# Layer-1 norm homes and pair positions, attention output rounding moved to ScalarE, gated merge summed in PSUM, and one more peeled FFN body

A Trainium2 kernel in raw Bass, reviewed for correctness before it was run.

## The reference

~~~python
import math
import jax, jax.numpy as jnp
from jax import lax
import numpy as np
D_MODEL = 1024
BATCH = 1
SEQ = 256
DEPTH = 2
GRID_W = 64
CTX_LEN = 256
HEAD_DIM = 64
MIX_WIDTH = D_MODEL
FOURIER_GROUPS = 4
FOURIER_WIDTH = MIX_WIDTH // 4
FOURIER_GROUP_DIM = FOURIER_WIDTH // FOURIER_GROUPS
GQA_HEADS = (MIX_WIDTH // 2) // HEAD_DIM
GQA_KV_HEADS = GQA_HEADS // 4
NA_HEADS = (MIX_WIDTH // 4) // HEAD_DIM
NA_WIN_H = 8
NA_WIN_W = 16
Q_BLOCK = 128
ROPE_THETA = 10000.0
ROPE_PAIRS_PER_AXIS = HEAD_DIM // 4
D_FF = 256 * math.ceil(8 * D_MODEL / 3 / 256)
N_BRANCHES = 3
N_MOD = 9
EPS = 1e-6
GQA_Q_WIDTH = GQA_HEADS * HEAD_DIM
GQA_KV_WIDTH = GQA_KV_HEADS * HEAD_DIM
NA_WIDTH = NA_HEADS * HEAD_DIM
PROJ_SPLITS = tuple(int(v) for v in np.cumsum([FOURIER_WIDTH, GQA_Q_WIDTH, GQA_KV_WIDTH, GQA_KV_WIDTH, NA_WIDTH, NA_WIDTH, NA_WIDTH]))
IN_PROJ_WIDTH = PROJ_SPLITS[-1] + N_BRANCHES * D_MODEL
kernel_name = "hybrid_gated_mixer_dit_block"
def rms_norm(x, gain):
    xf = x.astype(jnp.float32)
    y = xf * lax.rsqrt(jnp.mean(xf * xf, axis=-1, keepdims=True) + EPS)
    return (y * gain.astype(jnp.float32)).astype(x.dtype)
def modulate(u, shift, scale):
    return u * (1 + scale) + shift
def swiglu(u, w_in, w_out):
    a, g = jnp.split(u @ w_in, 2, axis=-1)
    return (jax.nn.silu(g) * a) @ w_out
def heads(t, n):
    return t.reshape(t.shape[0], t.shape[1], n, HEAD_DIM)
def axial_rope_tables(seq_len):
    t = jnp.arange(seq_len)
    row = (t // GRID_W).astype(jnp.float32)
    col = (t % GRID_W).astype(jnp.float32)
    freqs = ROPE_THETA ** (-jnp.arange(ROPE_PAIRS_PER_AXIS, dtype=jnp.float32) / ROPE_PAIRS_PER_AXIS)
    ang = jnp.concatenate([row[:, None] * freqs, col[:, None] * freqs], axis=-1)
    return jnp.cos(ang), jnp.sin(ang)
def apply_rope(x, cos, sin):
    xf = x.astype(jnp.float32).reshape(*x.shape[:-1], HEAD_DIM // 2, 2)
    x0, x1 = xf[..., 0], xf[..., 1]
    c, s = cos[None, :, None, :], sin[None, :, None, :]
    out = jnp.stack([x0 * c - x1 * s, x0 * s + x1 * c], axis=-1)
    return out.reshape(x.shape).astype(x.dtype)
def fourier_mix(u):
    b, t, _ = u.shape
    ug = u.astype(jnp.float32).reshape(b, t, FOURIER_GROUPS, FOURIER_GROUP_DIM)
    y = jnp.fft.fft2(ug, axes=(1, 3), norm="ortho").real
    return y.reshape(b, t, FOURIER_WIDTH).astype(u.dtype)
def gqa_attend(q, k, v):
    b, t, h, hd = q.shape
    kvh = k.shape[2]
    qg = q.reshape(b, t, kvh, h // kvh, hd)
    s = jnp.einsum("btkgd,blkd->bkgtl", qg, k).astype(jnp.float32) * (hd ** -0.5)
    p = jax.nn.softmax(s, axis=-1).astype(v.dtype)
    o = jnp.einsum("bkgtl,blkd->btkgd", p, v)
    return o.reshape(b, t, h * hd)
def gqa_latent(q, k_all, v_all):
    b, s, h, hd = q.shape
    qb = jnp.moveaxis(q.reshape(b, s // Q_BLOCK, Q_BLOCK, h, hd), 1, 0)
    out = lax.map(lambda blk: gqa_attend(blk, k_all, v_all), qb)
    return jnp.moveaxis(out, 0, 1).reshape(b, s, h * hd)
def neighbourhood_attention(q, k, v, k_ctx, v_ctx, rpb):
    b, s, nh, hd = q.shape
    rows = s // GRID_W
    kh = min(NA_WIN_H, rows)
    qg = jnp.moveaxis(q.reshape(b, rows, GRID_W, nh, hd), 1, 0)
    kg = k.reshape(b, rows, GRID_W, nh, hd)
    vg = v.reshape(b, rows, GRID_W, nh, hd)
    col = jnp.arange(GRID_W)
    cs = jnp.clip(col - NA_WIN_W // 2, 0, GRID_W - NA_WIN_W)
    band = (col[None, :] >= cs[:, None]) & (col[None, :] < cs[:, None] + NA_WIN_W)
    dc = jnp.clip(col[None, :] - col[:, None], -(NA_WIN_W - 1), NA_WIN_W - 1) + NA_WIN_W - 1
    scale = hd ** -0.5
    def row_block(args):
        q_row, r = args
        rs = jnp.clip(r - kh // 2, 0, rows - kh)
        k_blk = lax.dynamic_slice_in_dim(kg, rs, kh, axis=1)
        v_blk = lax.dynamic_slice_in_dim(vg, rs, kh, axis=1)
        dr = rs + jnp.arange(kh) - r + NA_WIN_H - 1
        bias = rpb[:, dr[:, None, None], dc[None, :, :]]
        bias = jnp.transpose(bias, (0, 2, 1, 3)).astype(jnp.float32)
        s_loc = jnp.einsum("bqhd,bikhd->bhqik", q_row, k_blk).astype(jnp.float32) * scale + bias[None]
        s_loc = jnp.where(band[:, None, :], s_loc, -jnp.inf).reshape(b, nh, GRID_W, kh * GRID_W)
        s_ctx = jnp.einsum("bqhd,bjhd->bhqj", q_row, k_ctx).astype(jnp.float32) * scale
        p = jax.nn.softmax(jnp.concatenate([s_loc, s_ctx], axis=-1), axis=-1).astype(v.dtype)
        p_loc = p[..., : kh * GRID_W].reshape(b, nh, GRID_W, kh, GRID_W)
        p_ctx = p[..., kh * GRID_W:]
        return (jnp.einsum("bhqik,bikhd->bqhd", p_loc, v_blk)
                + jnp.einsum("bhqj,bjhd->bqhd", p_ctx, v_ctx))
    out = lax.map(row_block, (qg, jnp.arange(rows)))
    return jnp.moveaxis(out, 0, 1).reshape(b, s, nh * hd)
def gated_merge(gate_logits, y_f, y_g, y_n):
    g_f, g_g, g_n = jnp.split(jax.nn.sigmoid(gate_logits), N_BRANCHES, axis=-1)
    return g_f * y_f + g_g * y_g + g_n * y_n
def token_mixer(ux, uh, w_in, q_norm, k_norm, na_rpb, w_fourier, w_gqa_out, w_na_out, w_o, cos, sin, ctx_out):
    fx, gqx, gkx, gvx, nqx, nkx, nvx, gatex = jnp.split(ux @ w_in, PROJ_SPLITS, axis=-1)
    fh, gqh, gkh, gvh, nqh, nkh, nvh, gateh = jnp.split(uh @ w_in, PROJ_SPLITS, axis=-1)
    gk_h = rms_norm(heads(gkh, GQA_KV_HEADS), k_norm)
    gv_h = heads(gvh, GQA_KV_HEADS)
    nk_h = heads(nkh, NA_HEADS)
    nv_h = heads(nvh, NA_HEADS)
    y_f = fourier_mix(fx) @ w_fourier
    q = apply_rope(rms_norm(heads(gqx, GQA_HEADS), q_norm), cos, sin)
    k = apply_rope(rms_norm(heads(gkx, GQA_KV_HEADS), k_norm), cos, sin)
    v = heads(gvx, GQA_KV_HEADS)
    y_g = gqa_latent(q, jnp.concatenate([gk_h, k], axis=1), jnp.concatenate([gv_h, v], axis=1)) @ w_gqa_out
    y_n = neighbourhood_attention(heads(nqx, NA_HEADS), heads(nkx, NA_HEADS), heads(nvx, NA_HEADS), nk_h, nv_h, na_rpb) @ w_na_out
    yx = gated_merge(gatex, y_f, y_g, y_n) @ w_o
    if not ctx_out:
        return yx, None
    y_fh = fourier_mix(fh) @ w_fourier
    y_gh = gqa_attend(rms_norm(heads(gqh, GQA_HEADS), q_norm), gk_h, gv_h) @ w_gqa_out
    y_nh = gqa_attend(heads(nqh, NA_HEADS), nk_h, nv_h) @ w_na_out
    yh = gated_merge(gateh, y_fh, y_gh, y_nh) @ w_o
    return yx, yh
def setup_inputs(seed: int = 0) -> dict:
    key = jax.random.key(seed)
    ks = jax.random.split(key, 24)
    f32 = jnp.float32
    L, D = DEPTH, D_MODEL
    def w(k, shape, fan_in, gain=1.0):
        return (gain * fan_in ** -0.5) * jax.random.normal(k, shape, f32)
    def g(k, shape):
        return 1.0 + 0.02 * jax.random.normal(k, shape, f32)
    return {
        "x": jax.random.normal(ks[0], (BATCH, SEQ, D), f32),
        "c": jax.random.normal(ks[1], (BATCH, D), f32),
        "ctx": jax.random.normal(ks[2], (BATCH, CTX_LEN, D), f32),
        "c_ctx": jax.random.normal(ks[3], (D,), f32),
        "mod_w": w(ks[4], (L, D, N_MOD * D), D, 0.5),
        "mod_b": 0.01 * jax.random.normal(ks[5], (L, N_MOD * D), f32),
        "norm_ffn1": g(ks[6], (L, D)),
        "ffn1_w_in": w(ks[7], (L, D, 2 * D_FF), D),
        "ffn1_w_out": w(ks[8], (L, D_FF, D), D_FF),
        "norm_mix": g(ks[9], (L, D)),
        "w_in": w(ks[10], (L, D, IN_PROJ_WIDTH), D),
        "q_norm": g(ks[11], (L, HEAD_DIM)),
        "k_norm": g(ks[12], (L, HEAD_DIM)),
        "na_rpb": 0.1 * jax.random.normal(ks[13], (L, NA_HEADS, 2 * NA_WIN_H - 1, 2 * NA_WIN_W - 1), f32),
        "w_fourier": w(ks[14], (L, FOURIER_WIDTH, D), FOURIER_WIDTH),
        "w_gqa_out": w(ks[15], (L, GQA_Q_WIDTH, D), GQA_Q_WIDTH),
        "w_na_out": w(ks[16], (L, NA_WIDTH, D), NA_WIDTH),
        "w_o": w(ks[17], (L, D, D), D),
        "norm_ffn2": g(ks[18], (L, D)),
        "ffn2_w_in": w(ks[19], (L, D, 2 * D_FF), D),
        "ffn2_w_out": w(ks[20], (L, D_FF, D), D_FF),
        "final_norm": g(ks[21], (D,)),
    }
def reference(x, c, ctx, c_ctx, mod_w, mod_b, norm_ffn1, ffn1_w_in, ffn1_w_out, norm_mix, w_in, q_norm, k_norm, na_rpb, w_fourier, w_gqa_out, w_na_out, w_o, norm_ffn2, ffn2_w_in, ffn2_w_out, final_norm):
    cos, sin = axial_rope_tables(x.shape[1])
    h = ctx
    for l in range(DEPTH):
        last = l == DEPTH - 1
        mx = jnp.split((jax.nn.silu(c) @ mod_w[l] + mod_b[l])[:, None, :], N_MOD, axis=-1)
        mh = jnp.split((jax.nn.silu(c_ctx) @ mod_w[l] + mod_b[l])[None, None, :], N_MOD, axis=-1)
        x = x + 0.5 * mx[2] * swiglu(modulate(rms_norm(x, norm_ffn1[l]), mx[0], mx[1]), ffn1_w_in[l], ffn1_w_out[l])
        h = h + 0.5 * mh[2] * swiglu(modulate(rms_norm(h, norm_ffn1[l]), mh[0], mh[1]), ffn1_w_in[l], ffn1_w_out[l])
        ux = modulate(rms_norm(x, norm_mix[l]), mx[3], mx[4])
        uh = modulate(rms_norm(h, norm_mix[l]), mh[3], mh[4])
        yx, yh = token_mixer(ux, uh, w_in[l], q_norm[l], k_norm[l], na_rpb[l], w_fourier[l], w_gqa_out[l], w_na_out[l], w_o[l], cos, sin, not last)
        x = x + mx[5] * yx
        x = x + 0.5 * mx[8] * swiglu(modulate(rms_norm(x, norm_ffn2[l]), mx[6], mx[7]), ffn2_w_in[l], ffn2_w_out[l])
        if not last:
            h = h + mh[5] * yh
            h = h + 0.5 * mh[8] * swiglu(modulate(rms_norm(h, norm_ffn2[l]), mh[6], mh[7]), ffn2_w_in[l], ffn2_w_out[l])
    return rms_norm(x, final_norm)
_drawn_inputs = setup_inputs
def setup_inputs(seed=0):
    import zlib
    import numpy as np
    out = dict(_drawn_inputs(seed))
    spreads = {}
    factors = {'mod_b': 5.071,
     'norm_ffn1': 8.0,
     'norm_mix': 8.0,
     'q_norm': 8.0,
     'k_norm': 8.0,
     'na_rpb': 8.0,
     'norm_ffn2': 8.0,
     'final_norm': 2.756}
    for name, (base, spread) in spreads.items():
        noise = np.random.default_rng([zlib.crc32(name.encode()), seed]).standard_normal(out[name].shape)
        drawn = base * np.exp(spread * noise) if base else spread * noise
        out[name] = __import__('jax').numpy.asarray(drawn.astype(out[name].dtype))
    for name, factor in factors.items():
        out[name] = (out[name] * factor).astype(out[name].dtype)
    return out
~~~

## The kernel before

This version passed the check below.

Parts that the change does not touch are left out, as marked.

~~~python
from contextlib import ExitStack
import numpy as np
import concourse.bass as bass
from concourse import mybir
F32 = mybir.dt.float32
F32R = mybir.dt.float32r
ALU = mybir.AluOpType
ACT = mybir.ActivationFunctionType
AX_X = mybir.AxisListType.X
P = 128
D = 1024
DC = D // P
SEQ = 256
CTX = 256
TOK = SEQ + CTX
TT = SEQ // P
DEPTH = 2
GRID_W = 64
ROWS = SEQ // GRID_W
HD = 64
KV_HEADS = 2
GQA_CHUNKS = 4
NA_HEADS = 4
WIN_H, WIN_W = 8, 16
D_FF = 2816
FH = D_FF // P // 2
FW = 256
FG = 64
N_MOD = 9
MODC = N_MOD * DC
EPS = 1e-6
COL_F, COL_Q, COL_K, COL_V = 0, 256, 768, 896
COL_NQ, COL_NK, COL_NV, COL_GATE = 1024, 1280, 1536, 1792
MG = 512
MK = 4
MGC = MG // P
N_START = 4
RING = 4
LO_SPLIT = 4
U_GAP = 16
V_MODB, V_N1, V_NM, V_N2, V_FIN, V_C, V_CC, V_QN, V_KN, V_ROWS = 0, 72, 80, 88, 96, 104, 112, 120, 121, 122
class Phase:
    def __init__(self, plan, steps, kd, w=None):
# ... lines 44 to 49 left out
        plan["g"] += steps * self.nu
    def at(self, j, c, i=0, per=0):
        q = self.nu * c + j
        slot = (self.g0 + q) % RING
# ... lines 54 to 58 left out
def build(nc, t, out):
    ctx = ExitStack()
    sem = {}
    def S(name):
        if name not in sem:
            sem[name] = ctx.enter_context(nc.semaphore(name))
        return sem[name]
    def place(st, name, shape, dt=F32):
        return st.enter_context(nc.sbuf_tensor(name, shape, dt))
    def sb(name, shape, dt=F32):
        return place(ctx, name, shape, dt)
    HEAD = ([("k", COL_K), ("q", 0)] + [("f", COL_F + P * c) for c in range(2)] + [("q", c) for c in range(1, GQA_CHUNKS)]
            + [("v", COL_V)] + [("nk", COL_NK + P * c) for c in range(2)] + [("nq", COL_NQ + P * c) for c in range(2)]
            + [("nv", COL_NV + P * c) for c in range(2)])
    QK = [0, 1, 4, 5, 6]
    ROWS_BANK = [0, 1, 2, 3, 5, 0, 1, 2]
    FILL0 = 8
    plan = {"g": 0, "loaded": [0] * RING}
    FFN_IN, FFN_OUT = [8, 8], [6, 5]
# ... lines 78 to 92 left out
    def head_bank(l, idx):
        return ROWS_BANK[idx] if by_token(l) else idx % 4
    def late_tokens(l):
        return SEQ if l == DEPTH - 1 else TOK
    def norm_tokens(k):
        return TOK if k < 5 else SEQ
    BG_PARTS = {(0, 1): {("in", 0): 5, ("out", 0): 4, ("in", 1): 5, ("out", 1): 2}, (0, 2): {("in", 0): 4, ("in", 1): 4},
                (1, 1): {("in", 0): 4, ("in", 1): 4}}
    BG_COUNT = {k: sum(v.values()) for k, v in BG_PARTS.items()}
    BG_BASE = {k: N_START + sum(BG_COUNT[o] for o in BG_COUNT if o < k) for k in BG_COUNT}
    START_GROUPS = (2, 0, 3, 1)
    N_COLS = N_MOD * D
    WIDE = 4 * MG
# ... lines 106 to 223 left out
    def wo_bank(m):
        return 6 if m == 1 else 2 + m % 2
    def first_sig(j, n):
        return (sq[:, 0, 0:n], sq[:, 1, 0:n], root[:, 0:n])[j]
    def y_cols(d):
        return tmp[:].rearrange("p a (b n) -> p (a b) n", n=SEQ)[:, d, :].rearrange("p a n -> p (a n)")
    def head_sq(c, n):
        return (sq[:, 0, 0:n], sq[:, 1, 0:n], tmp[:, 2, 0:n])[c % 3]
    bank = ctx.enter_context(nc.psum_tensor("bank", [P, 8, 512], F32))
    vec_bank = bank[:, 4, 0:DEPTH * V_ROWS].rearrange("p (l r) -> p l r", l=DEPTH)
    START_BANKS = ((2, 0), (3, 3), (7, 7))
    def scaled_chunk(k, d, v):
        cols = slice(SEQ * v, SEQ * v + SEQ)
        if k == 0 and d < len(START_BANKS):
            return bank[:, START_BANKS[d][v], cols]
        if k == 4 and d % 3 < 2:
            return bank[:, (4, 7)[d % 3], cols]
        if k == 5:
            return bank[:, (4, 6, 7)[d % 3], cols]
        return tmp[:, d % 3, cols]
    w_loaded = [S(f"w_loaded{i}") for i in range(RING)]
    mod_loaded = [S(f"mod_loaded{i}") for i in range(2)]
    first_loaded = [S(f"first_loaded{i}") for i in range(2 * N_START)]
    early_loaded = [S(f"early_loaded{i}") for i in range(RING)]
    rows_loaded = [S(f"rows_loaded{i}") for i in range(2)]
    vec_loaded = S("vec_loaded")
    ident_loaded = S("ident_loaded")
    const_loaded = S("const_loaded")
    def wait(eng, s, value):
        if not (isinstance(value, int) and value <= 0):
            eng.wait_ge(s, value)
    def turns(eng, n, body, peel=False):
        lo = int(peel)
        for q in range(lo):
            body(q)
        if n - lo > 1:
            with eng.Fori(lo, n) as i:
                body(i)
        elif n - lo == 1:
            body(lo)
    def bodies(eng, n, body, mods, peel=False):
        if mods:
            for i in range(n):
                body(i)
        else:
            turns(eng, n, body, peel)
    def finished(ph, j, c, i=0, per=0):
        return ph.at(j, c, i, per)[1] + 1
    def ffn_step(l, f, half):
# ... lines 273 to 279 left out
        return 3 * l + {1: 0, 0: 1, 2: 2}[f]
    def phase_of(k):
        l, w = divmod(k, 3)
        return phases[((l, 1, "in", 0), (l, "head"), (l, 2, "in", 0))[w]]
    def bodies_of_mods(l, f, part, half):
        parts = BG_PARTS.get((l, f), {})
        if (part, half) not in parts:
            return None
        names = list(parts)
        first = BG_BASE[l, f] + sum(parts[o] for o in names[:names.index((part, half))])
        lead = 1 if part == "in" and half == 0 and norm_of(l, f) else 0
        return {lead + q: first + q for q in range(parts[part, half])}
    def mods_done(l, f):
        return N_START + sum(BG_COUNT[k] for k in BG_COUNT if k <= (l, f)) // (DC // 2)
    def sums_before(k):
        return DC * (k - 1) - max(k - 5, 0)
    def last_direct(k, m):
        return norm_tokens(k) == SEQ and isinstance(m, int) and m == DC - 1
    MEAN_AT = {2 * TOK: 1, TOK + SEQ: 2, 2 * SEQ: 3}
    SPREAD_AT = {2 * TOK: 3, TOK + SEQ: 4, 2 * SEQ: 5}
    def first_bank(k):
        l, w = divmod(k, 3)
        return 0 if w == 1 else 2 * (ffn_step(l, (1, 0, 2)[w], 0) % 2)
    def first_x(k):
        if norm_tokens(k) == SEQ:
            return u_hi, u_lo
        return (first_hi_m, first_lo_m) if k % 3 == 2 else (first_hi_f, first_lo_f)
    def first_operand(k, v, cols=slice(0, SEQ)):
        if v:
            return u_hi[:, :, SEQ:TOK], u_lo[:, :, SEQ:TOK]
        return tuple(a[:, :, cols] for a in first_x(k))
    def folded_step(l, f, s):
        return norm_tokens(norm_of(l, f)) == SEQ and not (isinstance(s, int) and s == FH - 1)
    def folded_unit(l, f, half, i, c):
        return norm_tokens(norm_of(l, f)) == SEQ and not (half == 1 and isinstance(i, int) and i == DC // 2 - 1 and c == 1)
    def lo_half(n, hi_, lo_):
        return hi_[:, :, SEQ:TOK] if n == SEQ else lo_[:, :, 0:n]
    def u_lo_of(k):
# ... lines 318 to 324 left out
    def _(sp):
        sp.dma_start(ident[:], t["c_ident"]).then_inc(ident_loaded, 16)
        sp.dma_start(vec_rows[:], t["vec_rows"]).then_inc(vec_loaded, 16)
        for s in range(2):
            rows = (t["x"], t["ctx"])[s]
            sp.dma_start(tok_rows[:, TT * s:TT * s + TT, :], rows.rearrange("(a p) d -> p a d", p=P)).then_inc(rows_loaded[s], 16)
        def load(ph, srcs, j, c, i=0, per=0):
            slot, g, _ = ph.at(j, c, i, per)
            if isinstance(g, int) and RING <= g < 2 * RING:
# ... lines 334 to 356 left out
        for key in order:
# ... lines 358 to 380 left out
            elif key[1] == "head":
                w = t["w_in"][l].rearrange("(k p) c -> p k c", p=P)
                for idx, (kind, col) in enumerate(HEAD):
                    if kind == "q":
# ... lines 385 to 387 left out
                        for up in (0, 1):
                            sp.dma_start(w_raw[:, slot, :, HD * up:HD * up + HD], srcs[up][4]).then_inc(w_loaded[slot], 16)
                    else:
                        load(ph, [(0, P, 0, DC, w[:, :, col:col + P])], idx, 0)
# ... lines 392 to 416 left out
    def _(pool):
        for dst, name in ((head_mean, "c_head_mean"), (rope_swap, "c_rope_swap"), (band, "c_band")):
            pool.dma_start(dst[:], t[name]).then_inc(const_loaded, 16)
        pool.memset(ones_mean[:], 1.0 / D).then_inc(S("ones_set"), 1)
        pool.memset(ones_f[:], 1.0).then_inc(S("ones_set"), 1)
        pool.memset(eps_col[:], EPS).then_inc(S("ones_set"), 1)
        pool.memset(sil[:], 0.0).then_inc(S("sil_cleared"), 1)
        def lo_early(part):
            ks = slice(LO_SPLIT * part, LO_SPLIT * part + LO_SPLIT)
            for q in range(RING):
                pool.wait_ge(S("w_hi_ready") if part else S("early_hi_ready"), q + 1)
                pool.tensor_tensor(w_lo[:, q, ks, :], w_raw[:, q, ks, :], w_hi[:, q, ks, :].bitcast(F32),
                                   ALU.subtract).then_inc(S("w_lo_ready"), 1)
        def lo(ph, j, c, i=0, per=0):
            slot, g, _ = ph.at(j, c, i, per)
            n = ph.kd[j]
            pool.wait_ge(S("w_hi_ready"), g + 1)
            for k0, k1 in ((0, LO_SPLIT), (LO_SPLIT, n)):
                pool.tensor_tensor(w_lo[:, slot, k0:k1, :], w_raw[:, slot, k0:k1, :], w_hi[:, slot, k0:k1, :].bitcast(F32),
                                   ALU.subtract).then_inc(S("w_lo_ready"), 1)
        for key in order:
            ph = phases[key]
# ... lines 439 to 461 left out
    def _(act):
        def hi(ph, j, c, i=0, per=0):
            slot, g, loaded = ph.at(j, c, i, per)
            n = ph.kd[j]
            act.wait_ge(w_loaded[slot], loaded)
            wait(act, S("w_used"), g - RING + 1)
            act.activation(w_hi[:, slot, 0:n, :], w_raw[:, slot, 0:n, :], ACT.Copy).then_inc(S("w_hi_ready"), 1)
        def hi_early(q, part):
            ks = slice(LO_SPLIT * part, LO_SPLIT * part + LO_SPLIT)
# ... lines 471 to 480 left out
        def square_at(M, k, par, m, n):
            act.wait_ge(S("x_done"), M + 1)
            wait(act, S("ssq_added"), sums_before(k) + m - 1)
            act.activation(sq[:, par, 0:n], x[:, bass.ds(m, 1), 0:n].rearrange("p a n -> p (a n)"), ACT.Square).then_inc(S("sq_ready"), 1)
        def first_scaled(k, m, i=0):
            act.wait_ge(S("x_done"), x_count(k) + m + 1 + i * 2)
# ... lines 487 to 498 left out
        def norm(k, key=None):
# ... lines 500 to 534 left out
            if k:
                act.wait_ge(S("rstd_spread"), k + 1)
                act.activation(rstd[:, 0:n], bank[:, 5, 0:n], ACT.Copy).then_inc(S("rstd_copied"), 1)
                for q in (4, 5) if n == TOK else (5,):
                    hi(ph, q % ph.nu, q // ph.nu)
# ... lines 540 to 546 left out
        def copy_mod(G):
            act.wait_ge(S("mod_mm"), 2 * G + 2)
            wait(act, S("mod_turned"), G)
            act.activation(mod_part[:], bank[:, 6, :], ACT.Copy).then_inc(S("mod_copied"), 1)
        def ffn(l, f):
            k = norm_of(l, f)
            n = norm_tokens(k)
            nxt = norm_of(l, f) + 1
            if (l, f) in BG_BASE and k:
                act.wait_ge(S("u_ready"), DC * k + 1)
                load_mod(BG_BASE[l, f])
            def next_mod(mods, i):
                if mods and i in mods and mods[i] + 1 < BG_BASE[l, f] + BG_COUNT[l, f]:
                    load_mod(mods[i] + 1)
            for half in (0, 1):
# ... lines 562 to 565 left out
                def silu(s, c, i=0):
                    if folded_step(l, f, s):
                        act.wait_ge(S("gate_added"), half * (FH - 1) + s)
                    else:
                        act.wait_ge(S("w_used"), finished(phases[l, f, "in", half], 1, c, i, 2))
# ... lines 571 to 639 left out
        for l in range(DEPTH):
            ffn(l, 1)
            wait(act, S("o_ready"), job0[l] // 2)
            act.wait_ge(S("mod_mm"), 2 * BG_BASE[l, 1] + 2 * BG_COUNT[l, 1])
            act.dma_start(dft_chan[:], t["c_dft_chan"]).then_inc(S("dft_loaded"), 16)
            act.dma_start(dft_tok[:], t["c_dft_tok"]).then_inc(S("dft_loaded"), 16)
            norm(norm_of(l, 0), (l, "head"))
            ph = phases[l, "head"]
            act.wait_ge(S("u_ready"), DC * (norm_of(l, 0) + 1))
            act.dma_start(rope_cs, t["c_rope"]).then_inc(S("rope_loaded"), 16)
            act.dma_start(bias[:], t["na_bias"][l]).then_inc(S("bias_loaded"), 16)
# ... lines 651 to 654 left out
            def root_head(c):
# ... lines 656 to 659 left out
                act.activation(root[:, 0:n], bank[:, 4, 0:n], ACT.Sqrt, bias=eps_col[:, 0:1]).then_inc(S("qk_root"), 1)
            def copy_head(idx, dst, at):
                n = head_tokens(l, HEAD[idx][0])
                act.wait_ge(S("w_used"), finished(ph, idx, 0))
# ... lines 664 to 677 left out
            root_head(1)
            hi_ahead(8)
            square_head(3)
            root_head(2)
            hi_ahead(9)
            square_head(4)
            root_head(3)
            hi_ahead(10)
            copy_head(7, vT[:, 0, :], head_bank(l, 7)).then_inc(S("head_copied"), 1)
            hi_ahead(11)
            root_head(4)
            def copy_vn(c):
                act.wait_ge(S("vt_ready"), 3 * l + c + 1)
                act.activation(Vn[:, :, P * c:P * c + P], bank[:, 6 + (c > 0), :].rearrange("p (k d) -> p k d", k=4), ACT.Copy)\
                   .then_inc(S("vn_ready"), 1)
            copy_vn(0)
            js = jobs(l)
            NP = len(js) // 2
            def exps(q):
                kind, c, up, s = js[q]
                J = job0[l] + q
                keys = TOK if s == 0 else CTX
                act.wait_ge(S("max_ready"), J + 1)
                wait(act, S("pt_ready"), J - 1)
                for b in range(TT):
                    last = act.activation(probs[:, J % 2, b, 0:keys], bank[:, 2 * (J % 2) + b, 0:keys], ACT.Exp,
                                          bias=smax[:, J % 2, b:b + 1], accum_out=rsum[:, J % 2, b:b + 1])
                last.then_inc(S("exp_done"), 1)
            def copy_pt(q):
                J = job0[l] + q
                kind, c, up, s = js[q]
                act.wait_ge(S("pt_ready"), J + 1)
                wait(act, S("o_ready"), J // 2)
                src = bank[:, 5, :].rearrange("p (k t) -> p k t", k=2)
                dst = pT[:, J % 2, 2:4, :] if s == 0 else pT[:, J % 2, 1:2, :]
                act.activation(dst, src if s == 0 else src[:, 0:1, :], ACT.Copy).then_inc(S("pt_act"), 1)
            def evict(u):
                kind, at, _, k1 = u
                if k1 < DC:
                    return
                if kind == "head":
                    which, first = {"nk": (nqk, 8), "nq": (nqk, 8), "nv": (vT, 11)}[HEAD[at][0]]
                    copy_head(at, which[:, at - first, :], 7).then_inc(S("fill_copied"), 1)
                    hi_ahead(at + RING)
                elif kind == "gate":
                    n = late_tokens(l)
                    act.wait_ge(S("qk_normed"), 5 * (l + 1))
                    act.wait_ge(S("w_used"), finished(phases[l, "gate"], at, 0, 0, 1))
                    act.activation(first_sig(at, n), bank[:, 7, 0:n], ACT.Copy).then_inc(S("fill_copied"), 1)
                    if at < 2:
                        hi_ahead(len(HEAD) + at + RING)
                elif kind == "vt":
                    copy_vn(at)
            for p, (middle, before, after) in enumerate(between(l)):
                for up in (0, 1):
                    if p:
                        copy_pt(2 * p - 2 + up)
                for up in (0, 1):
                    if p < NP:
                        exps(2 * p + up)
                for u in before + after:
                    evict(u)
            key = (l, "gate")
            ph = phases[key]
            n = late_tokens(l)
            def gate(i, j):
                act.wait_ge(S("w_used"), finished(ph, j, 0, i, 1))
                wait(act, S("prod_done"), DC * l + i)
                act.activation(sig[:, j, 0:n], bank[:, j, 0:n], ACT.Sigmoid).then_inc(S("sig_ready"), 1)
            act.wait_ge(S("fill_copied"), 9 * (l + 1))
            for j in range(3):
                act.activation(first_sig(j, n), first_sig(j, n), ACT.Sigmoid).then_inc(S("sig_ready"), 1)
            def body(i, last=False):
                hi(ph, 2, 0, i, 1)
                gate(i, 0)
                hi(ph, 3, 0, i, 1)
                gate(i, 1)
                if not last:
                    hi(ph, 0, 1, i, 1)
# ... lines 757 to 788 left out
        for a in range(TT):
            act.wait_ge(S("yt_first"), a + 1)
            act.activation(y_rows[:, a, 0:512], bank[:, 2 * a, :], ACT.Copy, scale=rstd[:, a:a + 1]).then_inc(S("y_rows_act"), 1)
    @block.vector
    def _(dve):
# ... lines 794 to 828 left out
        def add_squares(k, m, par, n):
# ... lines 830 to 832 left out
            wait(dve, S("ssq_added"), sums_before(k) + m)
            dve.tensor_tensor(ssq[:, 0:n], ssq[:, 0:n], sq[:, par, 0:n], ALU.add).then_inc(S("ssq_added"), 1)
        def first_split(k, m, i=0):
            dve.wait_ge(S("first_hi_done"), DC * (k - 1) + m + 1 + i * 2)
# ... lines 837 to 842 left out
        def rstd_of(k):
# ... lines 844 to 847 left out
            dve.tensor_tensor(rstd[:, 0:n].rearrange("p (a t) -> p a t", t=P), ident[:].unsqueeze(1).to_broadcast([P, tiles, P]),
                              rstd_col[:, 0:tiles].unsqueeze(2).to_broadcast([P, tiles, P]), ALU.mult).then_inc(S("rstd_diag"), 1)
        def scale(k, d, v):
            cols = slice(SEQ * v, SEQ * v + SEQ)
# ... lines 852 to 857 left out
        def start_norm():
            def scaled(d, vs=(0, 1)):
                if d >= DC // 2 + 1:
                    dve.wait_ge(S("u_ready"), d - 2)
                for v in vs:
                    last = scale(0, d, v)
                if vs[-1] == 1:
                    last.then_inc(S("t_ready"), 1)
            def left(d):
                for v in range(2):
# ... lines 868 to 871 left out
                    last = remainder(0, d, v)
                last.then_inc(S("u_ready"), 1)
            half = DC // 2
            dve.wait_ge(S("rstd_spread"), 1)
# ... lines 876 to 882 left out
            scaled(3, (0,))
            left(1)
            scaled(3, (1,))
            left(2)
            left(3)
            start_scale(1)
            scaled(half)
            scaled(half + 1)
            start_shift(1)
            scaled(half + 2)
            for d in range(half, DC):
                left(d)
                if d == half:
                    scaled(DC - 1)
        def norm(k):
            n = norm_tokens(k)
            rstd_of(k)
            dve.wait_ge(S("rstd_spread"), k + 1)
            def scaled(d):
                if d >= 3:
                    dve.wait_ge(S("u_ready"), DC * k + d - 2)
                for v in range(n // SEQ):
                    last = scale(k, d, v)
                last.then_inc(S("t_ready"), 1)
            scaled(0)
            done = 1
            for d in range(DC):
                q = DC * k + d
                ahead = 2 if k >= 4 and d else 1
                while done < min(DC, d + ahead + 1):
                    scaled(done)
                    done += 1
                dve.wait_ge(S("u_hi_done"), q + 1)
                for v in range(n // SEQ):
                    last = remainder(k, d, v)
                last.then_inc(S("u_ready"), 1)
            dve.wait_ge(S("rstd_copied"), k)
            ph = phase_of(k)
            dve.wait_ge(S("w_used"), finished(ph, 1 % ph.nu, 1 // ph.nu))
            b = first_bank(k)
            link(dve.tensor_copy(shift_sum[:], bank[:, b:b + 2, SEQ:SEQ + 2]))
        def mod_extract(G, layer, group):
            dve.wait_ge(S("mod_turned"), G + 1)
            parts = bank[:, 7, :].rearrange("p (a j r) -> p r a j", a=MGC, j=4)[:, 0:2]
            dve.tensor_reduce(modcol[:, layer, :, bass.ds(group * MGC, MGC)], parts, AX_X, ALU.add).then_inc(S("mod_kept"), 1)
        def wide_extract(mods, i):
            if not (mods and i in mods and wide_of(mods[i])[1] == DC // 2 - 1):
                return
            G = mods[i]
# ... lines 932 to 942 left out
        def update_halves(done, b, m, k, count):
            dve.wait_ge(S("w_used"), done)
            xs = x[:, bass.ds(m, 1), 0:SEQ].rearrange("p a n -> p (a n)")
            for h, added in ((0, "x_half_done"), (1, "x_done")):
                if h:
                    dve.wait_ge(S("x_half_done"), count)
                dve.scalar_tensor_tensor(out=xs, in0=bank[:, b, SEQ * h:SEQ * h + SEQ], scalar=colG[:, k, 0, bass.ds(m, 1)],
                                         in1=xs, op0=ALU.mult, op1=ALU.add).then_inc(S(added), 1)
        def update(done, b, m, k, n):
            dve.wait_ge(S("w_used"), done)
# ... lines 953 to 958 left out
        def ffn(l, f):
# ... lines 960 to 962 left out
            for half in (0, 1):
                s0 = ffn_step(l, f, half)
                mods = bodies_of_mods(l, f, "in", half)
                def hidden(s, c, i=0):
                    b = (s0 + c) % 2
                    if folded_step(l, f, s):
                        dve.wait_ge(S("w_used"), finished(phases[l, f, "in", half], 1, c, i, 2))
                        add_halves(2 * b + 1, sums_of(6, b)).then_inc(S("gate_added"), 1)
                        add_halves(2 * b, sums_of(7, b)).then_inc(S("up_added"), 1)
                        dve.wait_ge(S("up_added"), half * (FH - 1) + s)
                    up = sums_of(7, b) if folded_step(l, f, s) else bank[:, 2 * b, 0:n]
                    dve.wait_ge(S("silu_ready"), s0 + s + 1)
                    dve.tensor_tensor(hf[:, b, 0:n], up, sg[:, b, 0:n], ALU.mult).then_inc(S("h_prod"), 1)
                    split_hidden(s, b)
                def split_hidden(s, b):
# ... lines 978 to 981 left out
                    dve.tensor_tensor(lo_half(n, h_hi, h_lo)[:, bass.ds(s, 1)].rearrange("p a n -> p (a n)"), hf[:, b, 0:n],
                                      hs.bitcast(F32), ALU.subtract).then_inc(S("h_ready"), 1)
                def first_hidden():
                    b = s0 % 2
# ... lines 986 to 1019 left out
                def body(i):
                    for c in range(2):
# ... lines 1022 to 1026 left out
                        if half == 1:
# ... lines 1028 to 1030 left out
                            else:
                                m = c + i * 2
                                dve.wait_ge(S("x_done"), m0 + m + 1)
                                dve.tensor_scalar(y_cols(bass.ds(m, 1)), x[:, bass.ds(m, 1), 0:SEQ].rearrange("p a n -> p (a n)"),
                                                  vec[:, 0, bass.ds(V_FIN + m, 1)], None, ALU.mult).then_inc(S("y_ready_t"), 1)
                    wide_extract(mods, i)
                bodies(dve, DC // 2 - 1, body, mods, peel=half == 1 and nxt == 1)
# ... lines 1038 to 1059 left out
        for l in range(DEPTH):
# ... lines 1061 to 1085 left out
            def head_norm(c):
# ... lines 1087 to 1095 left out
                dve.scalar_tensor_tensor(out=qk[:, c, 0:n], in0=qk[:, c, 0:n], scalar=gain, in1=roots,
                                         op0=ALU.mult, op1=ALU.mult).then_inc(S("qk_normed"), 1)
            def rope(c):
                dve.wait_ge(S("rope_loaded"), 16 * (l + 1))
                dve.wait_ge(S("qk_swapped"), 5 * l + c + 1)
                link(dve.tensor_tensor(ssq[:, 0:SEQ], bank[:, 5, 0:SEQ], rope_cs[:, 1, :], ALU.mult))
                link(dve.tensor_tensor(ssq[:, SEQ:TOK], qk[:, c, 0:SEQ], rope_cs[:, 0, :], ALU.mult))
                dve.tensor_tensor(qk[:, c, 0:SEQ], ssq[:, SEQ:TOK], ssq[:, 0:SEQ], ALU.add).then_inc(S("qk_ready"), 1)
            def mask_bias(j):
                dve.wait_ge(S("bias_loaded"), 16 * (l + 1))
# ... lines 1106 to 1114 left out
            n = late_tokens(l)
            def to_cat(src, c):
                link(dve.tensor_copy(cat_hi[:, c, 0:n], src))
                dve.tensor_tensor(cat_lo[:, c, 0:n], src, cat_hi[:, c, 0:n].bitcast(F32), ALU.subtract).then_inc(S("cat_ready"), 1)
            js = jobs(l)
            per = 2 if l == DEPTH - 1 else 4
            def maximum(q):
                kind, c, up, s = js[q]
                J = job0[l] + q
# ... lines 1124 to 1129 left out
                link(dve.tensor_reduce(smax[:, J % 2, :], sc, AX_X, ALU.max))
                dve.tensor_scalar(smax[:, J % 2, :], smax[:, J % 2, :], -1.0, None, ALU.mult).then_inc(S("max_ready"), 1)
            def fourier(c):
                dve.wait_ge(S("four_ready"), 2 * l + c + 1)
# ... lines 1134 to 1173 left out
            def normalise(q):
                kind, c, up, s = js[q]
                J = job0[l] + q
                keys = TOK if s == 0 else CTX
                dve.wait_ge(S("exp_done"), J + 1)
                link(dve.reciprocal(rrec[:, J % 2, :], rsum[:, J % 2, :]))
                for b in range(TT):
                    last = dve.tensor_scalar(probs[:, J % 2, b, 0:keys], probs[:, J % 2, b, 0:keys], rrec[:, J % 2, b:b + 1],
                                             None, ALU.mult)
                last.then_inc(S("p_ready"), 1)
            def copy_pt(q):
                kind, c, up, s = js[q]
                J = job0[l] + q
                dve.wait_ge(S("pt_ready"), J + 1)
                wait(dve, S("o_ready"), J // 2)
                src = bank[:, 4, :].rearrange("p (k t) -> p k t", k=2)
                dst = pT[:, J % 2, 0:2, :] if s == 0 else pT[:, J % 2, 0:1, :]
                dve.tensor_copy(dst, src if s == 0 else src[:, 0:1, :]).then_inc(S("pt_dve"), 1)
            def finish(p):
                if (2 * p + 2) % per == 0:
                    dve.wait_ge(S("o_ready"), job0[l] // 2 + p + 1)
                    to_cat(bank[:, 6, 0:n], 2 + 2 * p // per)
            NP = len(js) // 2
            for p in range(NP + 1):
                for up in (0, 1):
                    if p:
                        copy_pt(2 * p - 2 + up)
                    if p < NP:
                        maximum(2 * p + up)
                if p == 0:
                    head_norm(4)
                for up in (0, 1):
                    if p < NP:
                        normalise(2 * p + up)
                if p == 0:
                    rope(4)
                if p:
                    finish(p - 1)
                if p < 4:
                    mask_bias(p)
            key = (l, "gate")
            MG0 = DC * l
            def body(i):
                def gated(j):
                    dve.wait_ge(S("sig_ready"), 3 * MG0 + j + 1 + i * 3)
                    gates = first_sig(j, n) if isinstance(i, int) and i == 0 else sig[:, j, 0:n]
                    return dve.tensor_tensor(tmp[:, j, 0:n], bank[:, 3 + j, 0:n], gates, ALU.mult)
                for j in range(2):
                    dve.wait_ge(S("branch_done"), 2 * MG0 + j + 1 + i * 2)
                    last = gated(j)
                last.then_inc(S("two_gated"), 1)
                dve.wait_ge(S("two_gated"), MG0 + 1 + i)
                dve.tensor_tensor(tmp[:, 3, 0:n], tmp[:, 0, 0:n], tmp[:, 1, 0:n], ALU.add).then_inc(S("sum_step"), 1)
                dve.wait_ge(S("w_used"), finished(phases[key], 3, 0, i, 1))
                gated(2).then_inc(S("prod_done"), 1)
                dve.wait_ge(S("prod_done"), MG0 + 1 + i)
                dve.wait_ge(S("sum_step"), 2 * MG0 + 1 + i * 2)
                dve.tensor_tensor(tmp[:, 3, 0:n], tmp[:, 3, 0:n], tmp[:, 2, 0:n], ALU.add).then_inc(S("sum_step"), 1)
                dve.wait_ge(S("sum_step"), 2 * MG0 + 2 + i * 2)
                ms = mg_hi[:, bass.ds(i, 1), 0:n].rearrange("p a n -> p (a n)")
                dve.tensor_copy(ms, tmp[:, 3, 0:n]).then_inc(S("mg_hi_done"), 1)
                dve.wait_ge(S("mg_hi_done"), MG0 + 1 + i)
                dve.tensor_tensor(mg_lo[:, bass.ds(i, 1), 0:n].rearrange("p a n -> p (a n)"), tmp[:, 3, 0:n],
                                  ms.bitcast(F32), ALU.subtract).then_inc(S("mg_ready"), 1)
            turns(dve, DC, body, peel=True)
            dve.wait_ge(S("mod_kept"), mods_done(l, 1))
            columns_gate(k)
            columns_norm(k + 1)
            link(dve.memset(ssq[:], 0.0))
            for m in range(DC):
                update(finished(phases[l, "wo"], m % 2, m // 2), wo_bank(m), m, k, late_tokens(l))
                add_squares(k + 1, m, m % 2, norm_tokens(k + 1))
                first_split(k + 1, m)
            norm(k + 1)
            ffn(l, 2)
            if l + 1 < DEPTH:
                norm(k + 2)
        dve.wait_ge(S("root_ready"), 3 * DEPTH + 1)
        dve.reciprocal(rstd[:, 0:TT], root[:, 0:TT]).then_inc(S("row_rstd"), 1)
        dve.wait_ge(S("row_rstd"), 1)
        for a in range(TT):
            dve.wait_ge(S("yt_last"), a + 1)
            dve.tensor_scalar(y_rows[:, a, 512:D], bank[:, 2 * a + 1, :], rstd[:, a:a + 1], None, ALU.mult).then_inc(S("y_rows_dve"), 1)
    @block.tensor
    def _(pe):
        def products(ph, j, c, i, per, dst, hi_, lo_, k0, n, start, stop, k_wait=None, both_in=None):
            slot, g, _ = ph.at(j, c, i, per)
            nk = ph.kd[j]
# ... lines 1262 to 1271 left out
            last.then_inc(S("w_used"), 1)
        def three(dst, slot, kk, hi_, lo_, ka, n, start, stop):
            return three_of(dst, slot, kk, hi_[:, ka, 0:n], lo_[:, ka, 0:n], start, stop)
        def three_of(dst, slot, kk, hi_, lo_, start, stop):
            pe.matmul(dst, w_hi[:, slot, kk, :], hi_, start=start, stop=False)
            pe.matmul(dst, w_hi[:, slot, kk, :], lo_, start=False, stop=False)
# ... lines 1278 to 1283 left out
        def pair(ph, units, dsts, n, k, first=True):
# ... lines 1285 to 1292 left out
            for kk in range(DC):
# ... lines 1294 to 1297 left out
                else:
                    pe.wait_ge(S("u_ready"), DC * k + kk + 1)
                for u, (s, d, nn) in enumerate(zip(slots, dsts, n)):
                    ends = kk == 0, kk == DC - 1
# ... lines 1302 to 1320 left out
        def start_pairs(n):
            ph = phases[order[0]]
            def part(c, j, kk):
                slot, g, _ = ph.at(j, c)
                pe.wait_ge(S("w_lo_ready"), 2 * c + j + 1 + (RING if kk >= LO_SPLIT else 0))
                pe.wait_ge(S("u_ready"), kk + 1)
                last = three(bank[:, 2 * c + j, 0:n], slot, kk, u_hi, u_lo, kk, n, kk == 0, kk == DC - 1)
                if kk == DC - 1:
# ... lines 1329 to 1393 left out
        def ffn(l, f):
            k = norm_of(l, f)
            n = norm_tokens(k)
            for half in (0, 1):
# ... lines 1398 to 1403 left out
                        pe.wait_ge(S("gate_scaled"), 2 * l + f - 1)
                        pe.wait_ge(S("up_scaled"), 2 * l + f - 1)
                    else:
                        wait(pe, S("h_prod"), s0 + s - 1)
                    if isinstance(s, int) and s < 2 and half == 0:
                        pair(ph, [(0, s), (1, s)], [2 * b, 2 * b + 1], [n, n], k, s == 0)
                        return
                    for j in range(2):
                        products(ph, j, c, i, 2, bank[:, 2 * b + j, 0:n], u_hi, lo_half(n, u_hi, u_lo), 0, n, True, True,
                                 both_in=2 * b + j if folded_step(l, f, s) else None)
                def body(i):
                    if half == 0 and not k and isinstance(i, int) and i == 0:
                        start_pairs(n)
                        return
                    for c in range(2):
                        hidden(c + i * 2, c, i)
                        if c == 0 and mods and i in mods:
                            wide_rounds(mods[i])
                bodies(pe, FH // 2, body, mods, peel=half == 0)
                hidden(FH - 1, FH - 1, 0)
                ph = phases[l, f, "out", half]
                m0 = out_step(l, f, half)
                mods = bodies_of_mods(l, f, "out", half)
                def body(i):
                    for c in range(2):
                        pe.wait_ge(S("x_done"), m0 - 1 + c + i * 2)
                        for j in range(2):
                            def hidden_wait(kc):
                                if kc == 0:
                                    pe.wait_ge(S("h_ready"), s0 + FH - 2)
                                elif kc >= FH - 2:
                                    pe.wait_ge(S("h_ready"), s0 + kc + 1)
                            products(ph, j, c, i, 2, bank[:, 4 + c, 0:n], h_hi, lo_half(n, h_hi, h_lo), j * FFN_OUT[0], n,
                                     j == 0, j == 1, hidden_wait if c == 0 else None,
                                     4 + c if folded_unit(l, f, half, i, c) else None)
                        if c == 0 and mods and i in mods:
                            wide_rounds(mods[i])
# ... lines 1441 to 1473 left out
        for l in range(DEPTH):
# ... lines 1475 to 1504 left out
            def unit(idx, at):
                n = head_tokens(l, HEAD[idx][0])
                products(ph, idx, 0, 0, 0, bank[:, at, 0:n], u_hi, u_lo, 0, n, True, True)
            def part_of(ph, j, per, n, at, k0, k1):
                slot, g, _ = ph.at(j, 0, 0, per)
                for kk in range(k0, k1):
# ... lines 1511 to 1594 left out
            NP = len(js) // 2
            def scores(p):
# ... lines 1597 to 1603 left out
                if p:
                    pe.wait_ge(S("exp_done"), job0[l] + 2 * p)
                else:
                    pe.wait_ge(S("head_copied"), 3 * l + 3)
# ... lines 1608 to 1643 left out
            def transposes(q):
                kind, c, up, s = js[q]
                J = job0[l] + q
# ... lines 1647 to 1697 left out
            N = len(js)
# ... lines 1699 to 1750 left out
IN_NAMES = ["x", "c", "ctx", "c_ctx", "mod_w", "mod_b", "norm_ffn1", "ffn1_w_in", "ffn1_w_out", "norm_mix", "w_in", "q_norm",
            "k_norm", "na_rpb", "w_fourier", "w_gqa_out", "w_na_out", "w_o", "norm_ffn2", "ffn2_w_in", "ffn2_w_out", "final_norm"]
def constants():
# ... lines 1754 to 1776 left out
    c["c_band"] = np.where(np.tile(inside, (2, 1)), 0.0, -1e30).astype(f32)
# ... lines 1778 to 1785 left out
def kernel(**inputs):
# ... lines 1787 to 1802 left out
    for name, v in feed.items():
        arrays[f"in_{name}"] = v
        t[name] = nc.dram_tensor(f"in_{name}", v.shape, mybir.dt.from_np(v.dtype), kind="ExternalInput").ap()
    out = nc.dram_tensor("out_y", (SEQ, D), F32, kind="ExternalOutput").ap()
# ... lines 1807 to 1810 left out
~~~

## The change

The change shortens several VectorE-bound stretches. Rounding of each finished attention chunk into `cat_hi` moves to ScalarE through a new `cat_rounded` semaphore, and VectorE's remainder is deferred so that it no longer stalls the next pair. The gated merge keeps its running sum in PSUM bank 7 instead of `tmp`. Norm 5 gets a fourth home for scaled chunks so it can run two ahead without waiting on its latest remainder. Its mean and spread matmuls come one chunk earlier, and TensorE peels a second body in the last FFN.

~~~diff
--- before.py
+++ after.py
@@ -238,9 +238,9 @@
             return bank[:, START_BANKS[d][v], cols]
         if k == 4 and d % 3 < 2:
             return bank[:, (4, 7)[d % 3], cols]
         if k == 5:
-            return bank[:, (4, 6, 7)[d % 3], cols]
+            return bank[:, (4, 6, 7)[d % 4 - 1], cols] if d % 4 else tmp[:, 0, cols]
         return tmp[:, d % 3, cols]
     w_loaded = [S(f"w_loaded{i}") for i in range(RING)]
     mod_loaded = [S(f"mod_loaded{i}") for i in range(2)]
     first_loaded = [S(f"first_loaded{i}") for i in range(2 * N_START)]
@@ -294,10 +294,10 @@
     def sums_before(k):
         return DC * (k - 1) - max(k - 5, 0)
     def last_direct(k, m):
         return norm_tokens(k) == SEQ and isinstance(m, int) and m == DC - 1
-    MEAN_AT = {2 * TOK: 1, TOK + SEQ: 2, 2 * SEQ: 3}
-    SPREAD_AT = {2 * TOK: 3, TOK + SEQ: 4, 2 * SEQ: 5}
+    MEAN_AT = {2 * TOK: 1, TOK + SEQ: 2, 2 * SEQ: 2}
+    SPREAD_AT = {2 * TOK: 3, TOK + SEQ: 4, 2 * SEQ: 4}
     def first_bank(k):
         l, w = divmod(k, 3)
         return 0 if w == 1 else 2 * (ffn_step(l, (1, 0, 2)[w], 0) % 2)
     def first_x(k):
@@ -692,8 +692,9 @@
                    .then_inc(S("vn_ready"), 1)
             copy_vn(0)
             js = jobs(l)
             NP = len(js) // 2
+            per = 2 if l == DEPTH - 1 else 4
             def exps(q):
                 kind, c, up, s = js[q]
                 J = job0[l] + q
                 keys = TOK if s == 0 else CTX
@@ -727,16 +728,25 @@
                     if at < 2:
                         hi_ahead(len(HEAD) + at + RING)
                 elif kind == "vt":
                     copy_vn(at)
+            def round_cat(p):
+                if (2 * p + 2) % per == 0:
+                    act.wait_ge(S("o_ready"), job0[l] // 2 + p + 1)
+                    act.activation(cat_hi[:, 2 + 2 * p // per, 0:late_tokens(l)], bank[:, 6, 0:late_tokens(l)], ACT.Copy)\
+                       .then_inc(S("cat_rounded"), 1)
             for p, (middle, before, after) in enumerate(between(l)):
                 for up in (0, 1):
                     if p:
                         copy_pt(2 * p - 2 + up)
                 for up in (0, 1):
                     if p < NP:
                         exps(2 * p + up)
-                for u in before + after:
+                for u in before:
+                    evict(u)
+                if p:
+                    round_cat(p - 1)
+                for u in after:
                     evict(u)
             key = (l, "gate")
             ph = phases[key]
             n = late_tokens(l)
@@ -897,19 +907,20 @@
         def norm(k):
             n = norm_tokens(k)
             rstd_of(k)
             dve.wait_ge(S("rstd_spread"), k + 1)
+            homes = 4 if k == 5 else 3
             def scaled(d):
-                if d >= 3:
-                    dve.wait_ge(S("u_ready"), DC * k + d - 2)
+                if d >= homes:
+                    dve.wait_ge(S("u_ready"), DC * k + d - homes + 1)
                 for v in range(n // SEQ):
                     last = scale(k, d, v)
                 last.then_inc(S("t_ready"), 1)
             scaled(0)
             done = 1
             for d in range(DC):
                 q = DC * k + d
-                ahead = 2 if k >= 4 and d else 1
+                ahead = 2 if k == 5 and d else 1
                 while done < min(DC, d + ahead + 1):
                     scaled(done)
                     done += 1
                 dve.wait_ge(S("u_hi_done"), q + 1)
@@ -1190,15 +1201,19 @@
                 dst = pT[:, J % 2, 0:2, :] if s == 0 else pT[:, J % 2, 0:1, :]
                 dve.tensor_copy(dst, src if s == 0 else src[:, 0:1, :]).then_inc(S("pt_dve"), 1)
             def finish(p):
                 if (2 * p + 2) % per == 0:
-                    dve.wait_ge(S("o_ready"), job0[l] // 2 + p + 1)
-                    to_cat(bank[:, 6, 0:n], 2 + 2 * p // per)
+                    c = 2 + 2 * p // per
+                    dve.wait_ge(S("cat_rounded"), (DC - 2) * l + c - 1)
+                    dve.tensor_tensor(cat_lo[:, c, 0:n], bank[:, 6, 0:n], cat_hi[:, c, 0:n].bitcast(F32), ALU.subtract)\
+                       .then_inc(S("cat_ready"), 1)
             NP = len(js) // 2
             for p in range(NP + 1):
                 for up in (0, 1):
                     if p:
                         copy_pt(2 * p - 2 + up)
+                    if p > 1 and up == 0:
+                        finish(p - 2)
                     if p < NP:
                         maximum(2 * p + up)
                 if p == 0:
                     head_norm(4)
@@ -1206,35 +1221,36 @@
                     if p < NP:
                         normalise(2 * p + up)
                 if p == 0:
                     rope(4)
-                if p:
+                if p == NP:
                     finish(p - 1)
                 if p < 4:
                     mask_bias(p)
             key = (l, "gate")
             MG0 = DC * l
             def body(i):
-                def gated(j):
+                total = bank[:, 7, 0:n]
+                def gated(j, dst):
                     dve.wait_ge(S("sig_ready"), 3 * MG0 + j + 1 + i * 3)
                     gates = first_sig(j, n) if isinstance(i, int) and i == 0 else sig[:, j, 0:n]
-                    return dve.tensor_tensor(tmp[:, j, 0:n], bank[:, 3 + j, 0:n], gates, ALU.mult)
-                for j in range(2):
-                    dve.wait_ge(S("branch_done"), 2 * MG0 + j + 1 + i * 2)
-                    last = gated(j)
-                last.then_inc(S("two_gated"), 1)
+                    return dve.tensor_tensor(dst, bank[:, 3 + j, 0:n], gates, ALU.mult)
+                dve.wait_ge(S("branch_done"), 2 * MG0 + 1 + i * 2)
+                gated(0, total)
+                dve.wait_ge(S("branch_done"), 2 * MG0 + 2 + i * 2)
+                gated(1, tmp[:, 1, 0:n]).then_inc(S("two_gated"), 1)
                 dve.wait_ge(S("two_gated"), MG0 + 1 + i)
-                dve.tensor_tensor(tmp[:, 3, 0:n], tmp[:, 0, 0:n], tmp[:, 1, 0:n], ALU.add).then_inc(S("sum_step"), 1)
+                dve.tensor_tensor(total, total, tmp[:, 1, 0:n], ALU.add).then_inc(S("sum_step"), 1)
                 dve.wait_ge(S("w_used"), finished(phases[key], 3, 0, i, 1))
-                gated(2).then_inc(S("prod_done"), 1)
+                gated(2, tmp[:, 2, 0:n]).then_inc(S("prod_done"), 1)
                 dve.wait_ge(S("prod_done"), MG0 + 1 + i)
                 dve.wait_ge(S("sum_step"), 2 * MG0 + 1 + i * 2)
-                dve.tensor_tensor(tmp[:, 3, 0:n], tmp[:, 3, 0:n], tmp[:, 2, 0:n], ALU.add).then_inc(S("sum_step"), 1)
+                dve.tensor_tensor(total, total, tmp[:, 2, 0:n], ALU.add).then_inc(S("sum_step"), 1)
                 dve.wait_ge(S("sum_step"), 2 * MG0 + 2 + i * 2)
                 ms = mg_hi[:, bass.ds(i, 1), 0:n].rearrange("p a n -> p (a n)")
-                dve.tensor_copy(ms, tmp[:, 3, 0:n]).then_inc(S("mg_hi_done"), 1)
+                dve.tensor_copy(ms, total).then_inc(S("mg_hi_done"), 1)
                 dve.wait_ge(S("mg_hi_done"), MG0 + 1 + i)
-                dve.tensor_tensor(mg_lo[:, bass.ds(i, 1), 0:n].rearrange("p a n -> p (a n)"), tmp[:, 3, 0:n],
+                dve.tensor_tensor(mg_lo[:, bass.ds(i, 1), 0:n].rearrange("p a n -> p (a n)"), total,
                                   ms.bitcast(F32), ALU.subtract).then_inc(S("mg_ready"), 1)
             turns(dve, DC, body, peel=True)
             dve.wait_ge(S("mod_kept"), mods_done(l, 1))
             columns_gate(k)
@@ -1418,9 +1434,9 @@
                     for c in range(2):
                         hidden(c + i * 2, c, i)
                         if c == 0 and mods and i in mods:
                             wide_rounds(mods[i])
-                bodies(pe, FH // 2, body, mods, peel=half == 0)
+                bodies(pe, FH // 2, body, mods, peel=2 if half == 0 else 0)
                 hidden(FH - 1, FH - 1, 0)
                 ph = phases[l, f, "out", half]
                 m0 = out_step(l, f, half)
                 mods = bodies_of_mods(l, f, "out", half)
~~~

## The check

The check is the build for the chip, then a run in the instruction-level simulator with its race detector on. The run must end, and the outputs must be finite and agree with the reference within bounds. The ways it can end:

A. it passes
B. a data race: two accesses to the same memory (SBUF, PSUM or DRAM) that nothing orders, a PSUM bank conflict among them
C. a semaphore race: a wait that different increments can meet, or an increment or clear that is not ordered with a wait and can change what the wait sees
D. deadlock or hang: instructions wait on each other for ever, whether the build finds the cycle, the simulator stops, or the run times out
E. NaN or inf turns up in an output or on the way
F. wrong values: finite, but they differ from the reference by more than the check allows
G. a read of memory that was never written or still holds another tile's data, or an access out of bounds
H. the build refuses the kernel: no space, an operand or instruction that the hardware rules do not allow, or a check of the builder such as low-precision accumulation
I. the chip stops the program with an error

## The review, before the run

**Bank 7 in the gated merge (least trusted).** `total = bank[:, 7, 0:n]` is at most 512 fp32, one bank.
- Trip 0: the last earlier users are the gate fills that ScalarE evicts. `gated(0, total)` waits `sig_ready`. ScalarE signals that only after `act.wait_ge(S("fill_copied"), 9 * (l + 1))`, so PE write, ACT read and DVE write are ordered.
- During the trips PE uses banks 0–2 (gates) and 3–5 (branches), then 2, 3 and 6 for `wo`. Later PE use of bank 7 follows `mg_ready`.
- Each instruction has at most one PSUM tensor input.
- RAW inside a trip: `two_gated` sits on `gated(1)` and also covers the unsignalled `gated(0)`, as in the passing version. `sum_step` (2 per trip), `prod_done`, `mg_hi_done` and `mg_ready` keep their counts.
- Across trips, trip i+1's first product overwrites `total` directly after trip i's `mg_lo` subtract reads it. No wait on `mg_ready` separates them. `branch_done` and `sig_ready` appear to carry only `two_gated` or `prod_done` of trip i. Previously `tmp[:, 3]` was rewritten only after that trip's own `two_gated` wait.
- This is a write after a read on one in-order engine. VectorE does not start the next instruction until the earlier one has consumed its inputs, so it should be harmless. `norm` does wait on `u_ready` for the same kind of reuse, so a strict detector could object.

**Bank 6 and `cat_hi`/`cat_lo`.** PE writes, ACT reads after `o_ready`, and DVE reads after `cat_rounded`.
- Layer 0: NP=12, per=4, finishes at odd p, c=2..7. Layer 1: NP=6, per=2, c=2..7. That is six increments per layer, matching `(DC - 2) * l + c - 1`.
- `finish(p - 2)` for p=2..NP plus `finish(NP - 1)` covers every pair once.
- `cat_ready` keeps its total and order, so PE waits on it keep their meaning. PE's wait before reusing bank 6 is not shown. An ordering that relied only on `pt_dve` of the first job would now be too weak, because `finish` follows that copy.
- ACT Copy into `cat_hi` rounds as it does for `w_hi`.

**Deadlock.** `finish(p-2)` needs `round_cat(p-2)`, in ACT iteration p-1, which needs the output product of pair p-2. That product needs copies made in iteration p-1 and `finish(p-3)`, so every edge points backwards. ScalarE's next `copy_pt`, where one follows, already waited for the same `o_ready`, so there only the "after" evictions move behind it.

**Norm 5 homes.** Chunks 0..7 use tmp0, 4, 6, 7, tmp0, 4, 6, 7. Chunk 4 waits `u_ready` 41, which is remainder 0; chunk 5 waits 42. Both were issued before the wait, so there is no self-deadlock. ACT uses the same `scaled_chunk`, and its read is finished through `u_hi_done` before the remainder. Bank 5 is not a home. The `y_cols` writes to `tmp` come much later on VectorE. Norm 4 with `ahead` 1 and three homes is the pattern other norms use.

**MEAN_AT/SPREAD_AT.** Only the two-SEQ pair, norm 5, is affected. Mean at 2 needs the sums of squares, which do not depend on later chunks of that pair. Spread at 4 follows mean. No cycle.

**peel=2.** FFNs with background mods are already unrolled, so only layer 1's second FFN changes: bodies 0 and 1, then `Fori(2, 5)`. Steps 2 and 3 become integers. Step 2 probably now takes the `gate_scaled`/`up_scaled` wait, value 3, which the unrolled FFNs already use. For SEQ width this depends on `first_hidden` leaving the bank before signalling, which is not shown.

**Other.** Shapes and dtypes match, and bank 7 is written before it is read. The sum order is unchanged, so numerics should hold.

A 0.54, B 0.29, C 0.02, D 0.05, E 0.01, F 0.04, G 0.02, H 0.02, I 0.01

Forecast: A.

## The result

The version failed with a data race.

~~~text
RaceCondition: Single-core race (core 0)
WRITE(bank) without proper synchronization with prior op READ(bank) which is DVE instruction #441, but this WRITE is only synchronized with DVE instructions through #440.
Prior Instruction I-5407 : DVE TensorTensor wait:S[mg_hi_done]>=1 out=[dt.float32r@mg_lo_set:[[4096, 128], [1, 512]]] in=[dt.float32@bank_set+3584:[[4096, 128], [1, 512]], dt.float32@mg_hi_set:[[4096, 128], [1, 512]]] op=AluOpType.subtract  update:S[mg_ready]++1
Current Instruction I-5423 : DVE TensorTensor wait:S[sig_ready]>=R[DVE_tmp_5420] out=[dt.float32@bank_set+3584:[[4096, 128], [1, 512]]] in=[dt.float32@bank_set+1536:[[4096, 128], [1, 512]], dt.float32@sig_set:[[1536, 128], [1, 512]]] op=AluOpType.mult 
~~~

## The repair

A later version passed the same check. Against the failing version:

~~~diff
--- before.py
+++ after.py
@@ -1229,18 +1229,19 @@
             key = (l, "gate")
             MG0 = DC * l
             def body(i):
                 total = bank[:, 7, 0:n]
                 def gated(j, dst):
                     dve.wait_ge(S("sig_ready"), 3 * MG0 + j + 1 + i * 3)
                     gates = first_sig(j, n) if isinstance(i, int) and i == 0 else sig[:, j, 0:n]
                     return dve.tensor_tensor(dst, bank[:, 3 + j, 0:n], gates, ALU.mult)
                 dve.wait_ge(S("branch_done"), 2 * MG0 + 1 + i * 2)
+                wait(dve, S("mg_ready"), MG0 + i)
                 gated(0, total)
                 dve.wait_ge(S("branch_done"), 2 * MG0 + 2 + i * 2)
                 gated(1, tmp[:, 1, 0:n]).then_inc(S("two_gated"), 1)
                 dve.wait_ge(S("two_gated"), MG0 + 1 + i)
                 dve.tensor_tensor(total, total, tmp[:, 1, 0:n], ALU.add).then_inc(S("sum_step"), 1)
                 dve.wait_ge(S("w_used"), finished(phases[key], 3, 0, i, 1))
                 gated(2, tmp[:, 2, 0:n]).then_inc(S("prod_done"), 1)
                 dve.wait_ge(S("prod_done"), MG0 + 1 + i)
                 dve.wait_ge(S("sum_step"), 2 * MG0 + 1 + i * 2)
~~~

## Why

**What the message names.** The reader, I-5407, takes `bank_set+3584` as input. Since 3584 = 7 × 512, that is bank 7, or `total`. Its output is `mg_lo`, the operation is subtract, the wait is `mg_hi_done>=1` and the update is `mg_ready`. The code waits for `S("mg_hi_done"), MG0 + 1 + i`, so the value 1 means `MG0` = 0 and `i` = 0: the peeled first trip of layer 0.

The writer, I-5423, multiplies `bank_set+1536` (bank 3) by `sig_set` into `bank_set+3584`. That is `gated(0, total)` in a trip that takes its gates from `sig`, so it is inside the loop. Its `sig_ready` wait is held in a register, which also fits the loop. It is trip 1, because a trip-2 write would come after trip 1's own wait on `mg_hi_done`, which already covers trip 0's subtract.

**Why nothing orders them.** Trip 0 issues seven VectorE instructions: product 0, product 1, add, product 2, add, copy, subtract. The subtract's wait on `mg_hi_done` proves the copy complete. This matches the tool's "only synchronized with DVE instructions through #440", with the subtract as #441.

Trip 1 then waits for two things before it writes `total`:
- `branch_done` must reach 2·0 + 1 + 2 = 3.
- `sig_ready` must reach 0 + 0 + 1 + 3 = 4. The fourth increment is ScalarE's `gate(1, 0)`, which waits for `prod_done` ≥ 1. That is signalled by trip 0's `gated(2, ...)`, three instructions before the subtract.

TensorE's waits behind `branch_done`, and behind the `w_used` that `gate` also waits for, are in lines left out. The tool's text shows that they do not carry the subtract's completion either. The only semaphore that the subtract itself raises is `mg_ready`, and trip 1 does not wait for it before this write.

**Why the earlier version passed.** There the sum lived in `tmp[:, 3, 0:n]`. Its first write in a trip was the add after `dve.wait_ge(S("two_gated"), MG0 + 1 + i)`. That increment comes from product 1 of the same trip, which is queued behind the previous subtract. The first product went to `tmp[:, 0]`, whose last reader was covered by a `sum_step` wait. The change made the first product write straight into the buffer that the previous trip reads last, and so moved the write ahead of the wait that had protected it.

**The repair.** The one added line is `wait(dve, S("mg_ready"), MG0 + i)`, placed before `gated(0, total)`. In trip 1 of layer 0 it asks for `mg_ready` ≥ 1, the very update on I-5407. In general it asks for every earlier subtract. At layer 0 trip 0 the value is 0 and the helper skips it. At layer 1 trip 0 it is 8, which all eight trips of layer 0 have supplied. The signaller is always earlier in the same queue, so the wait adds no cycle. It is a true ordering of the reported pair, not a way round the detector.

**What is unrelated.** The repair leaves every other line of the change as it was, and that version passed. The fourth home in norm 5, `MEAN_AT`/`SPREAD_AT`, `cat_rounded` with the deferred `finish`, and `peel=2` therefore did not need changing.

**Not settled.** The run stopped at the first race, so it does not show whether the values of the failing version would have been right.

## On a chip

Probably only the checker objects, though no run on a chip is shown. The Trainium skill's page "VectorE: DVE Perf Modes" shows the next operation waiting until the last input of the earlier one is consumed, which would protect a write after a read. The same page says that some instructions start earlier and measures stale data only for reads after writes, so it does not prove this case safe.

## The review in hindsight

The review named the exact cause and chose another letter. It wrote that trip i+1's first product "overwrites `total` directly after trip i's `mg_lo` subtract reads it" and that "No wait on `mg_ready` separates them." It also saw that `tmp[:, 3]` used to be rewritten only after that trip's `two_gated` wait.

The step that went wrong is "VectorE does not start the next instruction until the earlier one has consumed its inputs, so it should be harmless." That answers whether the engine would corrupt data. The check asks whether a semaphore wait proves the reader complete, and the review thought it likelier than not that its detector accepts queue order for a write after a read.

The code argued against that assumption. In `norm`, `dve.wait_ge(S("u_ready"), DC * k + d - homes + 1)` has VectorE wait for its own earlier `remainder` before it overwrites a home. The review cited this very pattern and still gave B only 0.29. Its hedge that `sig_ready` and `branch_done` "appear to carry only" earlier increments could be narrowed for `sig_ready` from the printed line `wait(act, S("prod_done"), DC * l + i)`.

## What to carry to other kernels

When a loop's accumulator moves to a new buffer, find its first write in a trip and its last read in the trip before, and name the wait or explicit drain between them that proves the last reader complete. Moving the first write earlier, as when a product goes directly into the accumulator, can step ahead of a wait that protected the old buffer by accident. Under a race detector of this kind, program order on VectorE does not order a write after a read; a wait or an explicit drain must prove the reader complete, such as a wait on the engine's own semaphore.
